# A change to a kernel

A Trainium2 kernel in raw Bass. Each change is traced through the code before it is run; then its result is given, and at the end why.

## The inputs

From the reference program:

~~~python
D_MODEL = 1024
BATCH = 1
SEQ = 512
DEPTH = 2
MLA_HEADS = 4
QK_NOPE_DIM = 128
QK_ROPE_DIM = 64
QK_HEAD_DIM = QK_NOPE_DIM + QK_ROPE_DIM
V_HEAD_DIM = 128
Q_LORA_RANK = 256
KV_LORA_RANK = 128
ROPE_THETA = 10000.0
SB_HEADS = 4
SB_HEAD_DIM = 128
D_FF = 2816
CONV_WIDTH = 3
BLOCK_Q = 128
SUB = 16
N_SUB = BLOCK_Q // SUB
EPS = 1e-6
N_MOD = 6
MLA_WIDTH = MLA_HEADS * V_HEAD_DIM
SB_WIDTH = SB_HEADS * SB_HEAD_DIM
IN_SPLITS = (Q_LORA_RANK, KV_LORA_RANK, QK_ROPE_DIM, SB_WIDTH, SB_WIDTH, SB_WIDTH, D_MODEL, D_MODEL)
D_IN = sum(IN_SPLITS)
IN_SPLIT_POINTS = [sum(IN_SPLITS[:i + 1]) for i in range(len(IN_SPLITS) - 1)]
CTX_LEN = 256
GRID_W = 64
N_MIXERS = 2
N_HEADS = 16
N_KV_HEADS = 4
HEAD_DIM = D_MODEL // N_HEADS
KV_GROUP = N_HEADS // N_KV_HEADS
ROPE_PAIRS_PER_AXIS = HEAD_DIM // 4
Q_BLOCK = 128
CONV_WIDTH_2 = 31
CONV_PAD = CONV_WIDTH_2 // 2
D_FF_2 = (((8 * D_MODEL + 2) // 3 + 255) // 256) * 256
N_CONV_LAYERS = (DEPTH + N_MIXERS - 1) // N_MIXERS
def setup_inputs(seed=0):
    out = dict(first_inputs(seed))
    for name, value in second_inputs(seed + 1).items():
        if name != "x":
            out[name + "_2"] = value
    return out
def setup_inputs(seed=0):
    import zlib
    import numpy as np
    out = dict(_drawn_inputs(seed))
    spreads = {}
    factors = {'g_norm1': 8.0,
     'b_in': 6.863,
     'g_q_lat': 8.0,
     'g_kv_lat': 8.0,
     'g_q_head': 8.0,
     'g_k_head': 8.0,
     'g_norm2': 6.708,
     'b_conv': 6.88,
     'conv_b_pw1_2': 64.0,
     'conv_b_dw_2': 200.0,
     'conv_ln_g_2': 23.632,
     'conv_ln_b_2': 64.0,
     'conv_b_pw2_2': 64.0,
     'attn_q_g_2': 64.0,
     'attn_k_g_2': 64.0,
     'ctx_2': 4.085,
     'c_ctx_2': 4.177,
     'b_mod_2': 8.0,
     'norm_g_2': 6.834,
     'conv_w_pw1_2': 2.775,
     'conv_w_dw_2': 2.767,
     'attn_wq_2': 2.731,
     'attn_wk_2': 2.722}
    for name, (base, spread) in spreads.items():
        noise = np.random.default_rng([zlib.crc32(name.encode()), seed]).standard_normal(out[name].shape)
        drawn = base * np.exp(spread * noise) if base else spread * noise
        out[name] = __import__('jax').numpy.asarray(drawn.astype(out[name].dtype))
    for name, factor in factors.items():
        out[name] = (out[name] * factor).astype(out[name].dtype)
    return out
~~~

## The kernel

This version passes the check below. Parts that the changes do not touch are left out, as marked.

~~~python
import math
import numpy as np
import concourse.bass as bass
from concourse import mybir
ALU = mybir.AluOpType
ACT = mybir.ActivationFunctionType
AX = mybir.AxisListType
F32 = mybir.dt.float32
F32R = mybir.dt.float32r
I32 = mybir.dt.int32
P = 128
EPS = 1e-6
# ... lines 13 to 15 left out
class Tally:
# ... lines 17 to 25 left out
    def mark(self, name, *event, by=1):
        self.raised[name] = self.raised.get(name, 0) + by
        assert (name, event) not in self.at, (name, event)
        self.at[name, event] = self.raised[name]
        return self.sems[name], by
    def ready(self, name, *event):
        if self.known is None:
            return self.sems[name], self.at.get((name, event), 1)
        return self.sems[name], self.known[name, event]
# ... lines 35 to 59 left out
def write(nc, a, out, tally):
    mark, ready = tally.mark, tally.ready
    _, SEQ, D = a["x"].shape
    CTX = a["ctx_2"].shape[1]
    DEPTH = a["w_in"].shape[0]
    KD = D // P
# ... lines 66 to 76 left out
    CUTS = np.cumsum([0, 256, 128, 64, 512, 512, 512, D, D]).tolist()
    C_QL, C_KV, C_KR, C_Q, C_K, C_V, C_GM, C_GS, _ = CUTS
# ... lines 79 to 87 left out
    RAW, WS, TM = 3, 3, 3
    raw = [sb(f"raw{i}", [8 * P]) for i in range(RAW)]
# ... lines 90 to 108 left out
    MOD = {(b, l): sb(f"mod{b}_{l}", [6 * KD, b]) for b in (1, 2) for l in range(DEPTH)}
    DER = {(b, l): sb(f"der{b}_{l}", [4 * KD, b]) for b in (1, 2) for l in range(DEPTH)}
    vec_at, vec_rows = {}, []
    def vector(name, src, n, dup=False):
# ... lines 113 to 140 left out
    VEC = sum(r[1] for r in vec_rows)
# ... lines 142 to 146 left out
    def const(name, lo=0, n=None):
# ... lines 148 to 166 left out
    pos_i = at("pos_i", 24, [SEQ], I32)
# ... lines 168 to 195 left out
    JT = [nc.alloc_sbuf_tensor_at(f"both_tmp{i}", [P, SPAN], F32, offset=int(kc_base + 3136 * i)) for i in range(TM)]
    TMP = {**{("one", i): x for i, x in enumerate(TB)}, **{("both", i): x for i, x in enumerate(JT)}}
    SL = [nc.alloc_sbuf_tensor_at(f"both_gate{i}", [P, BOTH], F32, offset=int(tmp_base + 4 * BOTH * i)) for i in range(2)]
    U = [at(f"U{i}", 3.25 * i, [SPAN + 2 * PAD]) for i in range(2)]
    CV = at("CV", 6.5, [KD, SPAN])
    late = [at(f"late{i}", 31 + 3.125 * i, [SPAN]) for i in range(2)]
    prod = [at(f"prod{i}", 37.25 + 3.125 * i, [SPAN]) for i in range(3)]
    diag = at("diag", 46.75, [PE_TAPS, P])
    F_GROUPS = [(lo, min(lo + 4, FC)) for lo in range(0, FC, 4)]
    gb_h, gb_l = at("gb_h", 0, [4, BOTH], F32R), at("gb_l", 12, [4, BOTH], F32R)
    YB = at("YB", 24, [KD, BOTH])
    vt_c = [at(f"vt_c{i}", 16 + i, [CTX]) for i in range(2)]
    KT = (SEQ + CTX) // P
    V_BLOCKS = ((0, 1), (1, 0), (3, 4), (4, 3))
    q_parts = at("q_parts", 0, [2 * KD, SEQ], F32R)
    k_hi, k_lo = at("k_hi", 32, [KVH, SEQ + CTX], F32R), at("k_lo", 44, [KVH, SEQ + CTX], F32R)
    v_hi, v_lo = at("v_hi", 56, [KT, KVH + 2, HD], F32R), at("v_lo", 65, [KT, KVH + 2, HD], F32R)
    heads_in = [at(f"heads_in{i}", 74 + 2 * i, [SEQ]) for i in range(3)] + [spare]
    p2 = [nc.alloc_sbuf_tensor_at(f"p2{i}", [P, SEQ + CTX], F32, offset=int(hl_base + 8 * KB + 3 * KB * i)) for i in range(2)]
    p2 += [at(f"p2{i}", 74 + 3 * (i - 2), [SEQ + CTX]) for i in (2, 3)]
    p2.append(nc.alloc_sbuf_tensor_at("p24", [P, SEQ + CTX], F32, offset=int(tmp_base)))
    rs2 = [small[:, 32 + i:33 + i] for i in range(5)]
    ri2 = [small[:, 40 + i:41 + i] for i in range(5)]
    pt2_hi = [nc.alloc_sbuf_tensor_at(f"pt2_hi{i}", [P, KT, 2 * P], F32R, offset=int(hl_base - (16 - 6 * i) * KB)) for i in range(2)]
    pt2_lo = [nc.alloc_sbuf_tensor_at(f"pt2_lo{i}", [P, KT, 2 * P], F32R, offset=int(hl_base - (4 - 6 * i) * KB)) for i in range(2)]
    y2_h, y2_l = (q_parts[:, :, :].rearrange("p (j e) n -> p j e n", e=2)[:, :, e, :] for e in range(2))
    Y2 = at("Y2", 32, [KD, SEQ])
    x_out = [at(f"x_out{i}", 24 + 4 * i, [D]) for i in range(QT)]
    mx = [small[:, i:i + 1] for i in range(3)]
    nm = [small[:, 8 + i:9 + i] for i in range(3)]
    rs = [small[:, 16 + i:17 + i] for i in range(3)]
    ri = [small[:, 24 + i:25 + i] for i in range(3)]
    PS = nc.alloc_psum_tensor("PS", [P, 8, 512], F32)
    pieces = [], []
    for row, n, src, dup in vec_rows:
        while n:
            k = min(n, P - row % P)
            o = stage[row % P:row % P + k, row // P, :]
            to = pieces[row >= P]
            if dup:
                to.extend([(o[:, 0:64], src), (o[:, 64:128], src)])
            else:
                to.append((o, src[0:k, :]))
                src = src[k:, :]
# ... lines 240 to 246 stand in the diff
    slabs, split_no, release = [], {}, {}
    def full(job):
        return ready("bank_full%d" % bank_of[job], *job)
    def free(job):
        return tally.sems["bank_free%d" % bank_of[job]], use_of[job]
    def fill(job):
        return mark("bank_full%d" % bank_of[job], *job)
    def empty(job):
        return tally.sems["bank_free%d" % bank_of[job]], 1
    def bank(job, n=SEQ):
        if n > SEQ:
            return banks2(job, n)
        return PS[:, bank_of[job], 0:n]
    def banks2(job, n):
        b = bank_of[job]
        return PS[:, b:b + 2, :].rearrange("p b n -> p (b n)")[:, 0:n]
    MOD_BLOCKS = 6 * D // MOD_COLS
    mod_units, mod_events, mods_at = [], [], {}
    sums_over = {}
    attention_jobs = ([("k2", "x", g) for g in range(KVH)] + [("v2", "x", i) for i in range(2)]
                      + [("q2", "x", j) for j in range(KD)])
    CTX_HEADS = KVH + 2
    def stream(job):
        tag = job[1]
        if not isinstance(tag, tuple):
            return "x"
        return tag[1][-1] if tag[0] == "post" else "c" if tag[-1] == "c" else "x"
    def h_of(tag):
        if tag[-1] != "c":
            return Hh, Hl
        return HC[0 if tag[0:2] == ("n", 1) else 56]
    def head_in(job):
        return heads_in[attention_jobs.index(job) % len(heads_in)]
    def head_in_free(job):
        return full(("turned", *job)) if job[0] == "v2" else ready("low_parts", job)
    WARM = 8
    def by_pool(key):
        return key[0] in BLOCK_1_SLABS or key[0:2] == ("dn", 1)
    def low_ready(key):
        return ready("w_low_pool" if by_pool(key) else "w_low", key)
    block_cm = nc.Block()
    block = block_cm.__enter__()
    NS = {"x": SEQ, "c": CTX}
    @block.tensor
    def _(pe):
        def begin(job, ring="work"):
# ... lines 293 to 298 left out
            else:
                b, size = {"stat": 6, "mod": 7}[ring], 1
# ... lines 301 to 308 left out
        def slab(key, src, k, w, kind="split"):
            slabs.append((key, src if isinstance(src, list) else [(0, w, src)], k, w, kind))
            split_no[key] = len(split_no)
            pe.wait_ge(*low_ready(key))
            i = split_no[key] % WS
# ... lines 314 to 328 left out
        def linear(job, key, src, n):
            begin(job)
            w = slab(key, k_p(src), KD, src.shape[1])
            tally.h_reader[0] = job
            gemm(job, w, Hh, Hl, n).then_inc(*fill(job))
            release[key] = full(job)
            mods()
        def both(job, w, i, cols, x, c, first, last, streams="xc"):
            b, wh, wl = bank_of[job], w[0][:, i, cols], w[1][:, i, cols]
            for o, src, one in ((PS[:, b, :], x, "x"), (PS[:, b + 1, 0:CTX], c, "c")):
                if one in streams:
                    mm = three(o, wh, wl, src[0], src[1], first, last)
            return mm
        def linear_both(job, src, c_tag, kind="split"):
# ... lines 343 to 350 left out
        def linear_pair_both(tag, *two):
# ... lines 352 to 359 left out
            for s, t in (("x", tag), ("c", c_tag)):
                for i in range(KD):
                    pe.wait_ge(*ready("h_low", t, i))
                    for (job, _, _), w in zip(two, ws):
# ... lines 364 to 368 left out
        def linear_pair(tag, n, *two):
# ... lines 370 to 375 left out
            for i in range(KD):
                pe.wait_ge(*ready("h_low", tag, i))
                for (job, _, _), w in zip(two, ws):
# ... lines 379 to 385 left out
        def stat(job, parts, n, matrix="ones"):
            for ev, lo, hi, first, final in parts:
                if first:
                    begin(job, "stat" if stream(job) == "x" else "mod")
                pe.wait_ge(*ready("squares", ev))
                i = len(tally.squares) % 2
                tally.squares.append(ev)
                mm = pe.matmul(bank(job, n), const(matrix)[lo:hi, :], SQ[i][lo:hi, 0:n], start=first, stop=final,
                               skip_group_check=True)
                if final:
                    mm.then_inc(*fill(job))
                    tally.square_free[ev] = lambda: full(job)
                else:
                    mm.then_inc(*mark("squares_used", ev))
                    tally.square_free[ev] = lambda ev=ev: ready("squares_used", ev)
        def norm_stat(tag, c, n):
            stat(("ss", tag), [((tag, c), 0, P, c == 0, c == KD - 1)], n)
            if c == KD - 1 and stream(("ss", tag)) == "x":
                keep_warm()
# ... lines 405 to 408 left out
        def keep_warm(count=WARM):
            b = turn_of["work"]
            turn_of["work"] = (b + 1) % 6
            if holder.get(b):
                pe.wait_ge(*free(holder[b]))
            holder[b] = None
            for _ in range(count):
                pe.matmul(PS[:, b, :], const("ident"), cst[:, 0:512], start=True, stop=True)
# ... lines 417 to 441 left out
        def mods():
            pace[0] += 1
            if queue and pace[0] % pace[1] == 0:
                what, block_of, r = queue.pop(0)
                if what == "rows":
                    pe.wait_ge(*ready("mod_w_in", block_of, r))
                    mm = mod_rows(block_of, r, mod_w)
                    if r == KD - 1:
                        mm.then_inc(*fill(("mod", *block_of)))
                        mod_events.append(("row", block_of, len(slabs) + 3))
                    else:
                        mm.then_inc(*mark("mod_w_used", block_of, r))
                    mod_units.append((block_of, r, len(slabs)))
                elif what == "turn":
                    mod_turn(block_of)
                    mod_events.append(("column", block_of, len(slabs) + 3))
        def load_x(s):
            n = NS[s]
            for c in range(KD):
                job = ("x_t", s, c)
                begin(job)
                if c == 0:
                    pe.wait_ge(*ready("x_in", s))
                for t in range(n // P):
                    mm = pe.transpose(bank(job)[:, t * P:(t + 1) * P], xin[s][:, t, c * P:(c + 1) * P], const("ident"))
                mm.then_inc(*fill(job))
# ... lines 468 to 478 left out
        def ffn_both():
            tag, w2 = ("f", 0, "x"), a["ffn_w2_2"][0]
            for lo, hi in F_GROUPS:
                for f in range(lo, hi):
# ... lines 483 to 488 left out
                for j in range(KD):
                    key = ("dn_both", lo, j - j % 2, "w")
                    if j % 2 == 0:
                        w = slab(key, k_p(w2[lo * P:hi * P, j * P:(j + 2) * P]), hi - lo, 2 * P)
                    job = ("dn_both", lo, j)
                    begin(job, "pair")
                    for f in range(lo, hi):
# ... lines 496 to 498 left out
                        mm = both(job, w, f - lo, slice(j % 2 * P, (j % 2 + 1) * P), (g[0][0], g[1][0]), (g[0][1], g[1][1]),
                                  f == lo, f == hi - 1)
                    mm.then_inc(*fill(job))
                    release[key] = full(job)
                    if hi == FC and j > 0:
                        norm_stats(("post", ("ffn", 0, "x")), j - 1)
            norm_stats(("post", ("ffn", 0, "x")), KD - 1)
        def down(name, w_src, half, n, stat_tag):
            for j in range(KD):
                job = (*name, half, j)
                begin(job)
                for p, (lo, hi) in enumerate(PARTS):
                    key = (*job, p)
                    w = slab(key, k_p(w_src[(half * FH + lo) * P:(half * FH + hi) * P, j * P:(j + 1) * P]), hi - lo, P)
                    if j == 0:
                        pe.wait_ge(*ready("g_low", *name, half * FH + hi - 1))
                    mm = gemm(job, w, g_h[:, lo:hi, :], g_l[:, lo:hi, :], n, start=p == 0, stop=p == 1)
                    if p == 0:
                        mm.then_inc(*mark("w_used", key))
                        release[key] = ready("w_used", key)
                        mods()
                mm.then_inc(*fill(job))
                release[key] = full(job)
# ... lines 522 to 526 left out
        def conv_both():
# ... lines 528 to 536 left out
            for c in range(KD):
                for s, ring in (("x", "stat"), ("c", "mod")):
# ... lines 539 to 545 left out
            keep_warm(4)
            for s in ("x", "c"):
                pre(("ln", s), NS[s])
# ... lines 549 to 567 left out
        def pre(tag, n):
            for c in range(KD):
                norm_stat(tag, c, n)
        def attention_inputs():
# ... lines 572 to 575 left out
            stat(("ss", *jobs[0]), [(jobs[0], 0, P, True, True)], SEQ, "blocks")
            for i in range(2, len(jobs) + 2):
                if i < len(jobs):
                    name, _, g = job = jobs[i]
# ... lines 580 to 586 left out
                if one < len(jobs):
# ... lines 588 to 590 left out
                    else:
                        stat(("ss", *jobs[one]), [(jobs[one], 0, P, True, True)], SEQ, "blocks")
                if 0 <= i - CTX_HEADS < KVH:
                    ctx_key_stat(i - CTX_HEADS)
                if jobs[two][0] != "v2":
                    name, _, g = jobs[two]
# ... lines 597 to 601 left out
        def ctx_key_stat(g):
            stat(("ss", "k2", "c", g), [(("k2", "c", g), 0, P, True, True)], CTX, "blocks")
# ... lines 604 to 611 left out
        def latents(l):
            w_in, tag = a["w_in"][l], ("n1", l)
# ... lines 614 to 618 left out
            stat(("ss", "kv", l), [(("kv", l), 0, P, True, True)], SEQ)
            stat(("ss", "ql", l), [(("ql", l, j), 0, P, j == 0, j == QL - 1) for j in range(QL)], SEQ)
            for j in range(HEADS):
                linear(("q", l, j), ("q", l, j), w_in[:, C_Q + j * P:C_Q + (j + 1) * P], SEQ)
        def up_latents(l):
            key = ("ukv", l)
            w = slab(key, a["w_ukv"][l].rearrange("p (k c) -> p k c", k=1), 1, 2 * HEADS * P)
# ... lines 626 to 640 left out
            release[key] = full(job)
            W = NOPE + ROPE
            for pair in range(2):
                key = ("uq", l, pair)
                src = k_p(a["w_uq"][l][:, pair * 2 * W:(pair + 1) * 2 * W])
                w = slab(key, [(0, P, src[:, :, 0:P]), (P, 2 * P, src[:, :, W:W + P]),
# ... lines 647 to 657 left out
                release[key] = full(job)
        def keys_and_head_stats(l):
            w_in, tag = a["w_in"][l], ("n1", l)
            for i in range(2 * HEADS):
# ... lines 662 to 670 left out
                stat(("ss", side, l, h), [((side + "n", l, h), 0, P, True, False),
# ... lines 672 to 679 left out
        def stick_breaking(l):
# ... lines 681 to 717 left out
            mods_at["stick", l] = len(slabs)
# ... lines 719 to 722 left out
        def mla(l):
# ... lines 724 to 742 left out
            def pv(n, h, i):
                job = ("ym", l, h)
                if i == 0:
                    begin(job, "stat")
# ... lines 747 to 761 left out
        def merge(l):
            w_in, tag = a["w_in"][l], ("n1", l)
            for p in range(KD // 2):
# ... lines 765 to 767 left out
                for b, w_src, yh, yl in (("bm", "w_branch_mla", yml_h, yml_l), ("bs", "w_branch_sb", ysb_h, ysb_l)):
                    key = (b, l, p)
                    w = slab(key, k_p(a[w_src][l][:, 2 * p * P:(2 * p + 2) * P]), HEADS, 2 * P)
# ... lines 771 to 776 left out
                    release[key] = full(job)
                    mods()
        def ffn_1(l):
            tag = ("n2", l)
            for half in range(2):
# ... lines 782 to 788 left out
                down(("dn", 1, l, "x"), a["w_down"][l], half, SEQ,
                     ("n1", l + 1) if l + 1 < DEPTH else ("n", 0, "x"))
                if l == 1 and half == 0:
                    mods_at["load c"] = len(slabs)
                    load_x("c")
# ... lines 794 to 822 left out
                    mm.then_inc(*fill(rest))
            def pv(u):
                h, half = u // 2, u % 2
                job, g = ("y2", h), h * KVH // G_HEADS
                if half == 0:
                    begin(job, "mod")
                pe.wait_ge(*free(("pt2", h, 2 * half + 1)))
                pe.wait_ge(*free(("pt2_ctx", u)))
                b0 = V_BLOCKS[g][h % 2]
                o = bank(job)[:, half * 2 * P:(half + 1) * 2 * P]
                for kb in range(KT):
                    vh, vl = (v[:, kb, b0:b0 + 2, :].rearrange("p b d -> p (b d)") for v in (v_hi, v_lo))
                    ph, pl = pt2_hi[u % 2][:, kb, :], pt2_lo[u % 2][:, kb, :]
                    pe.matmul(o, vh, ph, start=kb == 0, stop=False, skip_group_check=True)
                    pe.matmul(o, vh, pl, start=False, stop=False, skip_group_check=True)
                    mm = pe.matmul(o, vl, ph, start=False, stop=kb == KT - 1, skip_group_check=True)
                mm.then_inc(*(fill(job) if half == 1 else mark("pt2_used", u)))
            for n in range(len(tiles) + 7):
                if n < len(tiles):
                    scores(n, *tiles[n])
                if n >= 8 and n % 2 == 0:
                    pv((n - 8) // 2)
                if 0 <= n - 4 < len(tiles):
                    turn(n - 4, *tiles[n - 4])
            for j in range(KD):
                job = ("wo2", j)
                begin(job)
                w = slab(job, k_p(a["attn_wo_2"][0, :, j * P:(j + 1) * P]), KD, P)
                if j == 0:
                    pe.wait_ge(*free(("y2", G_HEADS - 1)))
                gemm(job, w, y2_h, y2_l, SEQ).then_inc(*fill(job))
                release[job] = full(job)
                if j > 0:
                    norm_stat(("post", ("att", "x")), j - 1, SEQ)
            norm_stat(("post", ("att", "x")), KD - 1, SEQ)
        def vec_columns(tiles, event):
            pe.wait_ge(*ready(event))
            for v0 in range(tiles[0], tiles[-1] + 1, 4):
                job = ("vec", v0)
                begin(job)
                for v in range(v0, min(v0 + 4, tiles[-1] + 1)):
                    rows = min(P, VEC - v * P)
                    mm = pe.transpose(bank(job)[:, (v - v0) * P:(v - v0) * P + rows], stage[0:rows, v, :],
                                      const("ident")[0:rows, 0:rows])
                mm.then_inc(*fill(job))
# ... lines 868 to 877 stand in the diff
        pe.wait_ge(*ready("c_act", 2))
        start_mods(1, 0, 2)
        for l in range(DEPTH):
            latents(l)
            up_latents(l)
            keys_and_head_stats(l)
            stick_breaking(l)
            mla(l)
            merge(l)
            if l == 0:
                start_mods(1, 1, 3)
            for j in range(KD):
                job = ("wo", l, j)
                begin(job)
                w = slab(job, k_p(a["w_out"][l][:, j * P:(j + 1) * P]), KD, P)
                if j == 0:
                    pe.wait_ge(*ready("merged_low", l, KD - 1))
                gemm(job, w, mg_h, mg_l, SEQ).then_inc(*fill(job))
                release[job] = full(job)
                mods()
                if j > 0:
                    norm_stat(("n2", l), j - 1, SEQ)
            norm_stat(("n2", l), KD - 1, SEQ)
            ffn_1(l)
            if l == 0:
                start_mods(2, 0, 2)
                start_mods(2, 1, 2)
        assert not queue, queue
        pre(("n", 0, "c"), CTX)
        conv_both()
        for s in ("x", "c"):
            pre(("f", 0, s), NS[s])
        ffn_both()
        for s in ("x", "c"):
            pre(("n", 1, s), NS[s])
        attention_inputs()
        gqa_attend()
        pre(("f", 1, "x"), SEQ)
        ffn_2(1, "x")
        for t in range(QT):
            for half in range(2):
                job = ("out_t", t, half)
                begin(job)
                if t == 0 and half == 0:
                    pe.wait_ge(*ready("x_new", ("ffn", 1, "x"), KD - 1))
# ... lines 923 to 926 left out
    def first_slab(tag):
        return {"n1": ("kv", tag[1]), "n2": ("up", tag[1], 0, 0), "f": ("up1", *tag[1:], 0), "ln": ("pw2", tag[1], 0),
                "n": (("pw1a", "k2")[tag[1]] if tag[0] == "n" else "", tag[-1], 0)}[tag[0]]
    def slabs_ahead(key, done):
        while done[0] <= min(split_no[key] + 2, len(slabs) - 1):
            yield slabs[done[0]][0], done[0] % WS
            done[0] += 1
    def halves(slab, src, dst):
        _, _, k, w, kind = slab
        if kind != "twice":
            return src[:, 0:k * w], dst[:, 0:k * w]
        return (src[:, 0:k * w].rearrange("p (k c) -> p k c", k=k).unsqueeze(2).broadcast_to([P, k, 2, w]),
                dst[:, 0:2 * k * w].rearrange("p (k e c) -> p k e c", k=k, e=2))
    @block.vector
    def _(dve):
        keys = [s[0] for s in slabs]
        done = [0]
        slab_of = {s[0]: s for s in slabs}
        number = {s[0]: i for i, s in enumerate(slabs)}
        chain_n = [0]
        last = {"mod_t": None}
# ... lines 948 to 955 left out
        def ahead(key):
            for k, i in slabs_ahead(key, done):
                mod_work(done[0])
                if by_pool(k):
                    continue
                src, high = halves(slab_of[k], raw[number[k] % RAW], Wh[i])
                _, low = halves(slab_of[k], raw[number[k] % RAW], Wl[i])
                dve.wait_ge(*ready("w_high", k))
                dve.tensor_tensor(low, src, high.bitcast(F32), ALU.subtract).then_inc(*mark("w_low", k))
        def mod_work(slab_n):
            while mod_events and mod_events[0][2] <= slab_n:
                what, block_of, _ = mod_events.pop(0)
# ... lines 968 to 971 left out
        def mod_row_out(block_of):
            job = ("mod", *block_of)
            dve.wait_ge(*full(job))
            if last["mod_t"]:
                dve.wait_ge(*full(last["mod_t"]))
            last["mod_t"] = ("mod_t", *block_of)
# ... lines 978 to 1016 left out
        def norm_to_h(tag, n, g, sh, gains=None, ring="one"):
            s = stream(("ss", tag))
            high, lo = h_of(tag)
            rstd(("ss", tag), n, D)
# ... lines 1021 to 1039 left out
        def mod_out(b, l):
# ... lines 1041 to 1045 left out
            for v, (lo, hi) in parts.items():
                for i, part, g, plus in (((0, 1, ("g1", l), True), (1, 4, ("g2", l), True)) if b == 1 else
                                         ((0, 1, 0, True), (1, 4, 2, True), (2, 2, 1, False), (3, 5, 3, False))):
                    if lo <= part < hi:
# ... lines 1050 to 1056 left out
        def low_of(o, hi, i, n, name, *event):
            tmp_free[i] = after(dve.tensor_tensor(o, TMP[i][:, 0:n], hi.bitcast(F32), ALU.subtract), name, *event)
        def post_norm(tag, n, src, gg, ring="one"):
            s = tag[-1]
            rstd(("ss", ("post", tag)), n, D)
# ... lines 1062 to 1080 left out
        def conv_both():
# ... lines 1082 to 1132 left out
            for s in ("x", "c"):
                tag, n, slot = ("ln", s), NS[s], {}
                high, lo = h_of(tag)
                rstd(("ss", tag), n, D)
# ... lines 1137 to 1150 left out
        def ffn_both():
            norms_to_h("f", 0)
            for lo, hi in F_GROUPS:
                for f in range(lo, hi):
# ... lines 1155 to 1211 left out
        def attention_inputs():
# ... lines 1213 to 1215 left out
            for i in range(len(jobs) + 3):
# ... lines 1217 to 1226 left out
                if 2 <= i < len(jobs) + 2 and jobs[i - 2][0] != "v2":
                    name, _, g = jobs[i - 2]
# ... lines 1229 to 1241 left out
        def low_parts(job):
            name, _, g = job
# ... lines 1244 to 1253 left out
        def head_norm(job, n):
            name, s, g = job
            x = head_in(job)[:, :] if s == "x" else k_ctx[:, g, :]
            rstd(("ss", *job), n, HD)
            sr["x"] = after(scaled(x, x, vec("q_g" if name == "q2" else "k_g"), n), "head_scaled", *job)
        def vec_columns(tiles):
            for v0 in range(tiles[0], tiles[-1] + 1, 4):
                job = ("vec", v0)
                lo, hi = v0 * P, min(v0 + 4, tiles[-1] + 1) * P
                hi = min(hi, VEC)
                dve.wait_ge(*full(job))
                dve.tensor_copy(vcols[:, lo:hi], bank(job, hi - lo)).then_inc(*empty(job))
# ... lines 1266 to 1275 left out
        dve.wait_ge(*ready("pos_in"))
        dve.wait_ge(*ready("const_in"))
        t = own(dve.tensor_copy(angle[:, :], pos_i[:, :]))
# ... lines 1279 to 1299 left out
        for l in range(DEPTH):
            norm_to_h(("n1", l), SEQ, lambda c: col(1, l, "x", 6, c), lambda c: col(1, l, "x", 0, c),
# ... lines 1302 to 1308 left out
            rstd(("ss", "kv", l), SEQ, P)
# ... lines 1310 to 1314 left out
            rstd(("ss", "ql", l), SEQ, QL * P)
# ... lines 1316 to 1328 left out
            for i in range(2 * HEADS):
# ... lines 1330 to 1334 left out
                rstd(("ss", side, l, h), SEQ, NOPE + ROPE)
# ... lines 1336 to 1345 left out
            for pair in range(0, HEADS, 2):
# ... lines 1347 to 1365 left out
                for h in heads:
                    for i, (lo, n) in enumerate(((0, 512), (off[1], 512), (off[2], 256))):
# ... lines 1368 to 1517 left out
    def _(act):
        keys = [s[0] for s in slabs]
        slab_of = {s[0]: s for s in slabs}
        number = {s[0]: i for i, s in enumerate(slabs)}
# ... lines 1522 to 1526 left out
        def ahead(key):
            for k, i in slabs_ahead(key, done):
                n = number[k]
                src, high = halves(slab_of[k], raw[n % RAW], Wh[i])
                act.wait_ge(*ready("raw_in%d" % (n % RAW), k))
                if done[0] >= WS:
                    act.wait_ge(*release[keys[done[0] - WS]])
                act.activation(high, src, ACT.Copy).then_inc(*mark("w_high", k))
# ... lines 1535 to 1548 left out
        def square(event, src, n, rows=slice(0, P)):
# ... lines 1550 to 1571 left out
        def norm_to_h(tag, n, sh, between=None):
            root(("ss", tag), n)
            if stream(("ss", tag)) == "x":
# ... lines 1575 to 1583 left out
        def norms_to_h(kind, l, ctx_ready):
            x, c = (kind, l, "x"), (kind, l, "c")
            what = 3 if kind == "f" else 0
            norm_to_h(x, SEQ, lambda j: col(2, l, "x", what, j), lambda: squares_of_x(c, CTX, ctx_ready))
            norm_to_h(c, CTX, lambda j: col(2, l, "c", what, j))
        def squares_of_x(tag, n, ready_of):
            for c in range(KD):
                act.wait_ge(*ready_of(c))
                square((tag, c), XS["c" if tag[-1] == "c" else "x"][:, c, 0:n], n)
        def conv_both():
            norms_to_h("n", 0, lambda c: free(("x_t", "c", c)))
# ... lines 1595 to 1625 left out
            for s in ("x", "c"):
# ... lines 1627 to 1629 left out
                root(("ss", ("ln", s)), NS[s])
# ... lines 1631 to 1644 left out
            for s in ("x", "c"):
                root(("ss", ("post", ("conv", s))), NS[s])
# ... lines 1647 to 1649 left out
        def ffn_both():
            norms_to_h("f", 0, lambda c: ready("x_new", ("conv", "c"), c))
            for lo, hi in F_GROUPS:
                for f in range(lo, hi):
# ... lines 1654 to 1663 left out
                for j in range(KD):
# ... lines 1665 to 1669 left out
                    elif hi == FC:
                        act.wait_ge(*free(job))
                        squares_of_y(("ffn", 0), j)
            for s in ("x", "c"):
                root(("ss", ("post", ("ffn", 0, s))), NS[s])
        def high_of(o, event, n, name, *e):
            act.activation(o, tb(event)[:, 0:n], ACT.Copy).then_inc(*mark(name, *e))
        def ffn_2(l, s):
# ... lines 1678 to 1700 left out
            root(("ss", ("post", ("ffn", l, s))), n)
        def attention_inputs():
            norms_to_h("n", 1, lambda c: ready("x_new", ("ffn", 0, "c"), c))
            jobs = attention_jobs
            for i in range(len(jobs) + 3):
                g = i - CTX_HEADS
                if 0 <= g < KVH:
                    square(("k2", "c", g), k_ctx[:, g, :], CTX)
                if i < len(jobs):
                    name, _, c = job = jobs[i]
                    ahead(job)
                    o = head_in(job)[:, :]
                    if i >= len(heads_in):
                        act.wait_ge(*head_in_free(jobs[i - len(heads_in)]))
                    if name != "q2":
                        act.wait_ge(*full(job))
                        act.activation(k_ctx[:, c, :] if name == "k2" else vt_c[c][:, :], bank(job, BOTH)[:, SEQ:], ACT.Copy)
                    evict(job, o, SEQ)
                    if name != "v2":
                        act.wait_ge(*free(job))
                        square(job, o, SEQ)
                if 1 <= i <= len(jobs):
                    if jobs[i - 1][0] != "v2":
                        root(("ss", *jobs[i - 1]), SEQ)
                    else:
                        c = jobs[i - 1][-1]
                        turned = ("turned", *jobs[i - 1])
                        act.wait_ge(*full(turned))
                        act.activation(v_hi[:, 0:QT, 3 * c:3 * c + 2, :],
                                       bank(turned).rearrange("p (t g d) -> p t g d", t=QT, g=2), ACT.Copy)\
                           .then_inc(*mark("v_high", c))
                if 0 <= g < KVH:
                    root(("ss", "k2", "c", g), CTX)
                if i >= 3 and jobs[i - 3][0] != "v2":
                    high_parts(jobs[i - 3])
        def high_parts(job):
            name, _, g = job
            src = head_in(job)
            act.wait_ge(*ready("rotated", ("swap2", name, g)))
            if name == "k2":
                i = act.activation(k_hi[:, g, 0:SEQ], src[:, :], ACT.Copy)
            else:
                for e in range(2):
                    i = act.activation(q_parts[e * HD:(e + 1) * HD, 2 * g + e, :], src[e * HD:(e + 1) * HD, :], ACT.Copy)
            i.then_inc(*mark("high_parts", job))
        for i, (o, src) in enumerate(pieces[0]):
            act.dma_start(o, src).then_inc(*mark("vec_in", *([i] if i + 1 < len(pieces[0]) else []), by=16))
        act.wait_ge(*ready("c_in"))
        for b in (1, 2):
            act.activation(cact[b][:, :, :], cvec[b][:, :, :].rearrange("p v k -> p k v"), ACT.Silu).then_inc(*mark("c_act", b))
        def load_x(s):
# ... lines 1752 to 1763 stand in the diff
            ahead(("kv", l))
            evict(("kv", l), kv[:, :], SEQ, ACT.Identity, b_in(C_KV))
            ahead(("kr", l))
            evict(("kr", l), kr0[:, :], SEQ, ACT.Identity, vec(("b_kr", l)))
            for j in range(QL):
                ahead(("ql", l, j))
                evict(("ql", l, j), ql[:, j, :], SEQ, ACT.Identity, b_in(C_QL + j * P))
            act.wait_ge(*free(("kv", l)))
            square(("kv", l), kv[:, :], SEQ)
            for j in range(QL):
                act.wait_ge(*free(("ql", l, j)))
                square(("ql", l, j), ql[:, j, :], SEQ)
            root(("ss", "kv", l), SEQ)
            def sb_query(j):
                ahead(("q", l, j))
                evict(("q", l, j), q_sb[:, j, :], SEQ, ACT.Identity, b_in(C_Q + j * P))
            act.wait_ge(*ready("kv_scaled", l))
            high_of(kv_h[:, :], ("kv", l), SEQ, "kv_high", l)
            sb_query(0)
            root(("ss", "ql", l), SEQ)
            sb_query(1)
            for j in range(QL):
                act.wait_ge(*ready("ql_scaled", l, j))
                high_of(ql_h[:, j, :], ("ql", l, j), SEQ, "ql_high", l, j)
                sb_query(2 + j)
            ahead(("ukv", l))
            for h in range(HEADS):
                evict(("kn", l, h), kn[:, h, :], SEQ)
            for pair in range(2):
                ahead(("uq", l, pair))
                for h in (2 * pair, 2 * pair + 1):
                    evict(("qn", l, h), qn[:, h, :], SEQ)
                evict(("qr", l, pair), qr[:, pair, :], SEQ)
            for i in range(2 * HEADS):
                side, h = ("k", "q")[i // HEADS], i % HEADS
                half = slice((h % 2) * ROPE, (h % 2 + 1) * ROPE)
                ahead((("k", l, i) if i < HEADS else ("v", l, i - HEADS)))
                act.wait_ge(*free((side + "n", l, h)))
                square((side + "n", l, h), (kn if side == "k" else qn)[:, h, :], SEQ)
                act.wait_ge(*free(("kr", l) if side == "k" else ("qr", l, h // 2)))
                square((side + "r", l, h), kr0[half, :] if side == "k" else qr[half, h // 2, :], SEQ, half)
                if i < HEADS:
                    evict(("k", l, i), k_sb[:, i, :], SEQ, ACT.Identity, b_in(C_K + i * P))
                else:
                    h = i - HEADS
# ... lines 1809 to 1811 left out
                root(("ss", side, l, h), SEQ)
# ... lines 1813 to 1851 left out
            for p in range(KD // 2):
                for j in (2 * p, 2 * p + 1):
                    for g, (name, c0) in enumerate((("gm", C_GM), ("gs", C_GS))):
# ... lines 1855 to 1869 left out
            for half in range(2):
# ... lines 1871 to 1886 left out
                for j in range(KD):
# ... lines 1888 to 1890 left out
                    if half == 1:
                        act.wait_ge(*free(job))
                        square((("n1", l + 1) if l + 1 < DEPTH else ("n", 0, "x"), j), X[:, j, :], SEQ)
                if l == 1 and half == 0:
                    load_x("c")
        conv_both()
        squares_of_x(("f", 0, "x"), SEQ, lambda c: ready("x_new", ("conv", "x"), c))
        ffn_both()
        squares_of_x(("n", 1, "x"), SEQ, lambda c: ready("x_new", ("ffn", 0, "x"), c))
# ... lines 1900 to 1933 left out
        root(("ss", ("post", ("att", "x"))), SEQ)
        squares_of_x(("f", 1, "x"), SEQ, lambda c: ready("x_new", ("att", "x"), c))
# ... lines 1936 to 1939 left out
    def _(pool):
        for i, (o, src) in enumerate(pieces[1]):
            pool.dma_start(o, src).then_inc(*mark("vec_in_rest", *([i] if i + 1 < len(pieces[1]) else []), by=16))
        for d, one in enumerate(slabs):
            if not by_pool(one[0]):
                break
            src, high = halves(one, raw[d % RAW], Wh[d % WS])
            _, low = halves(one, raw[d % RAW], Wl[d % WS])
            pool.wait_ge(*ready("w_high", one[0]))
            pool.tensor_tensor(low, src, high.bitcast(F32), ALU.subtract).then_inc(*mark("w_low_pool", one[0]))
        for j in range(KD):
            for k in range(LATE_SUMS):
                m = j * LATE_SUMS + k
                pool.wait_ge(*(ready("tap_product", j, k) if k < LATE_SUMS - 1 else free(("taps", j))))
                if k > 0:
                    pool.wait_ge(*ready("late_taps", j, k - 1))
                o = late[j % 2][:, :]
                pool.tensor_tensor(o, o, prod[m % 3][:, :], ALU.add).then_inc(*mark("late_taps", j, k))
        def own(inst, *event):
            inst.then_inc(*mark("ctx_parts", *event))
            return ready("ctx_parts", *event)
        pool.wait_ge(*ready("x_new", ("ffn", 0, "x"), KD - 1))
        pool.wait_ge(*ready("head_scaled", "k2", "c", KVH - 1))
        pool.wait_ge(*free(("turned", "v2", "c", 1)))
        k = own(pool.tensor_copy(k_hi[:, :, SEQ:], k_ctx[:, :, :]), "k")
        pool.wait_ge(*k)
        pool.tensor_tensor(k_lo[:, :, SEQ:], k_ctx[:, :, :], k_hi[:, :, SEQ:].bitcast(F32), ALU.subtract)
        for c in range(2):
            v = v_ctx[:, :, c * P:(c + 1) * P].rearrange("p t (g d) -> p t g d", g=2)
            for o, src in ((slice(3 * c, 3 * c + 2), v), (slice(3 * c + 2, 3 * c + 3), v[:, :, 0:1, :])):
                v_h = own(pool.tensor_copy(v_hi[:, QT:, o, :], src), "v", c, o.start)
                pool.wait_ge(*v_h)
                i = pool.tensor_tensor(v_lo[:, QT:, o, :], src, v_hi[:, QT:, o, :].bitcast(F32), ALU.subtract)
        own(i)
        for n in range(G_HEADS * QT):
            h, i = divmod(n, QT)
            pool.wait_ge(*ready("sum_inverse", n))
            pool.tensor_scalar(p2[n % 5][:, :], p2[n % 5][:, :], ri2[n % 5], None, ALU.mult)\
                .then_inc(*mark("p2_scaled", h, i))
    @block.sync
    def _(sp):
        def load_x(s):
            for t in range(NS[s] // P):
                last = t == NS[s] // P - 1
                sp.dma_start(xin[s][:, t, :], (a["x"] if s == "x" else a["ctx_2"])[0, t * P:(t + 1) * P, :])\
                  .then_inc(*mark("x_in", s, *([] if last else [t]), by=16))
        cv_in = lambda o, v: (o, v.rearrange("(p t) -> p t", t=KD))
        sp.dma_start(cst[:, :], cst_dram[:, :]).then_inc(*mark("const_in", by=16))
        loads = [cv_in(cvec[2][:, 0, :], a["c_2"][0]), cv_in(cvec[2][:, 1, :], a["c_ctx_2"]),
# ... lines 1989 to 2000 stand in the diff
                block_of, r, _ = unit = mod_units.pop(0)
                if before:
                    sp.wait_ge(*(full(("mod", *before[0])) if before[1] == KD - 1 else ready("mod_w_used", *before[0:2])))
                before = unit
                b, l, c0 = block_of[0], block_of[1], block_of[2] * MOD_COLS
                w_mod = (a["w_ada"] if b == 1 else a["w_mod_2"])[l, :, c0:c0 + MOD_COLS]
                sp.dma_start(mod_w[:, :], w_mod.rearrange("(p t) c -> p t c", t=KD)[:, r, :])\
                  .then_inc(*mark("mod_w_in", block_of, r, by=16))
            if key == ("up", DEPTH - 1, 0, 1):
                sp.wait_ge(*full(("wo", DEPTH - 1, KD - 1)))
                load_x("c")
            if key == ("up", DEPTH - 1, 0, 0):
                sp.wait_ge(*ready("rotated", ("swap", "q", DEPTH - 1, 1)))
                sp.dma_start(turnC[:, :], turn_dram[:, 0:SEQ]).then_inc(*mark("turn_in", 0, by=16))
# ... lines 2015 to 2024 stand in the diff
            sp.dma_start(out[0, t * P:(t + 1) * P, :], x_out[t][:, :]).then_inc(*mark("stored", t, by=16))
        sp.wait_ge(*ready("stored", QT - 1))
    block_cm.__exit__(None, None, None)
BLOCK_1_SLABS = set("kv kr ql q ukv uq k v gm gs bm bs wo up".split())
SIGNALS = """const_in vec_in vec_in_rest mod_w_in mod_w_used c_in pos_in x_in turn_in c_act angle sines
w_high w_low w_low_pool w_used squares squares_used stat_ln stat_y h_pre h_high h_low x_new
conv tap_product late_taps diag centred ln_pre
g_high g_low hidden gate conv_last rotated kr_scaled qr_scaled kv_scaled kv_high kv_low ql_scaled ql_high
ql_low minus_abs log_part log_terms stick_w ysb_high neg_max p_scaled pt_used ym_high merged merged_high
merged_low head_scaled high_parts low_parts ctx_parts v_high v_low pt2_high neg_max2 p2_scaled sum_inverse pt2_used y2_high stored dve_chain act_chain""".split()
NAMES = ("x c positions w_ada b_ada g_norm1 w_in b_in g_q_lat w_uq g_kv_lat w_ukv g_q_head g_k_head w_branch_mla "
         "w_branch_sb w_out g_norm2 w_up w_conv b_conv w_down c_2 ctx_2 c_ctx_2 w_mod_2 b_mod_2 norm_g_2 "
         "conv_w_pw1_2 conv_b_pw1_2 conv_w_dw_2 conv_b_dw_2 conv_ln_g_2 conv_ln_b_2 conv_w_pw2_2 conv_b_pw2_2 "
         "attn_wq_2 attn_wk_2 attn_wv_2 attn_wo_2 attn_q_g_2 attn_k_g_2 ffn_w1_2 ffn_w3_2 ffn_w2_2").split()
def kernel(**inputs):
    import concourse.bacc as bacc
    from concourse.bass_utils import run_bass_kernel_spmd
    arrays = {n: np.ascontiguousarray(inputs[n]) for n in NAMES}
    known = None
    for _ in range(2):
        nc = bacc.Bacc("TRN2", target_bir_lowering=False, num_devices=1)
        t = {n: nc.dram_tensor("in_" + n, v.shape, mybir.dt.from_np(v.dtype), kind="ExternalInput").ap()
             for n, v in arrays.items()}
        out = nc.dram_tensor("out", arrays["x"].shape, F32, kind="ExternalOutput").ap()
        tally = Tally(known)
        write(nc, t, out, tally)
        known = tally.at
    r = run_bass_kernel_spmd(nc, [{"in_" + n: v for n, v in arrays.items()}], core_ids=[0])
    return r.results[0]["out"]
~~~

## The check

Each version is built for the chip and then run in the instruction-level simulator with its race detector on. The run must end, and the outputs must be finite and agree with the reference within bounds. A version can fail by a data race, a semaphore race, a deadlock, NaN or inf, wrong values, a read of memory that it has not written, or a refusal by the build. The simulator fills memory that was never written with NaN and refuses most reads of bytes that still belong to an earlier tile.

## Change 1, to the kernel above

~~~diff
--- before.py
+++ after.py
@@ -240,7 +240,7 @@
             row, n = row + k, n - k
     for n in (["bank_full%d" % b for b in range(8)] + ["bank_free%d" % b for b in range(8)]
               + ["raw_in%d" % r for r in range(RAW)]
-              + ["w0_in%d" % i for i in range(4)] + SIGNALS):
+              + ["w0_in%d" % i for i in range(KD)] + SIGNALS):
         tally.sems[n] = nc.alloc_semaphore(n)
     bank_of, use_of, uses = tally.banks, {}, {}
     holder, turn_of = {}, {"work": 0}
@@ -868,10 +868,14 @@
         pe.wait_ge(*ready("const_in"))
         vec_columns(range(1), "vec_in")
         load_x("x")
-        pre(("n1", 0), SEQ)
         pe.wait_ge(*ready("c_act", 1))
         for r in range(KD):
-            pe.wait_ge(*ready("w0_in%d" % (r // 2), *([r] if r % 2 == 0 else [])))
+            if r == 2:
+                for c in range(KD):
+                    stat(("ss", ("n1", 0)), [((("n1", 0), c), 0, P, c == 0, c == KD - 1)], SEQ)
+            if r > 2:
+                keep_warm(2)
+            pe.wait_ge(*ready("w0_in%d" % r))
             mm = mod_rows((1, 0, 0), r, w0[r])
         mm.then_inc(*fill(("mod", 1, 0, 0)))
         mod_turn((1, 0, 0))
@@ -1752,12 +1756,11 @@
             n = NS[s]
             for c in range(KD):
                 evict(("x_t", s, c), XS[s][:, c, 0:n], n)
-        load_x("x")
-        ahead(keys[0])
-        squares_of_x(("n1", 0), SEQ, lambda c: free(("x_t", "x", c)))
         act.wait_ge(*ready("angle"))
         own(act.activation(turnC[:, :], angle[:, :], ACT.Sin, scale=0.5))
         act.activation(turnS[:, :], angle[:, :], ACT.Sin).then_inc(*mark("sines"))
+        load_x("x")
+        squares_of_x(("n1", 0), SEQ, lambda c: free(("x_t", "x", c)))
         for l in range(DEPTH):
             b_in = lambda c: vec(("b_in", l), c // P) if c < C_KR else vec(("b_rest", l), (c - C_Q) // P)
             norm_to_h(("n1", l), SEQ, lambda c: col(1, l, "x", 0, c))
@@ -1989,12 +1992,19 @@
                  cv_in(cvec[1][:, 0, :], a["c"][0])]
         for i, (o, src) in enumerate(loads):
             sp.dma_start(o, src).then_inc(*mark("c_in", *([] if i == 2 else [i]), by=16))
+        sp.dma_start(pos_i[:, :], a["positions"][0:1, :].broadcast_to([P, SEQ])).then_inc(*mark("pos_in", by=16))
+        load_x("x")
+        def load_slab(n, src, k, w, key):
+            o = raw[n % RAW][:, 0:k * w].rearrange("p (k c) -> p k c", k=k)
+            for lo, hi, piece in src:
+                last = [] if hi == w else [lo]
+                sp.dma_start(o[:, :, lo:hi], piece).then_inc(*mark("raw_in%d" % (n % RAW), key, *last, by=16))
         for r in range(KD):
+            if r == KD - 1:
+                for n, (key, src, k, w, _) in enumerate(slabs[0:2]):
+                    load_slab(n, src, k, w, key)
             sp.dma_start(w0[r][:, :], a["w_ada"][0, :, 0:FIRST].rearrange("(p t) c -> p t c", t=KD)[:, r, :])\
-              .then_inc(*mark("w0_in%d" % (r // 2), *([r] if r % 2 == 0 else []), by=16))
-            if r == 1:
-                load_x("x")
-        sp.dma_start(pos_i[:, :], a["positions"][0:1, :].broadcast_to([P, SEQ])).then_inc(*mark("pos_in", by=16))
+              .then_inc(*mark("w0_in%d" % r, by=16))
         before = None
         for n, (key, src, k, w, kind) in enumerate(slabs):
             while mod_units and n >= (before[2] + 5 if before else 4):
@@ -2015,10 +2025,8 @@
                 sp.dma_start(turnS[:, :], turn_dram[:, SEQ:2 * SEQ]).then_inc(*mark("turn_in", by=16))
             if n >= RAW:
                 sp.wait_ge(*low_ready(slabs[n - RAW][0]))
-            o = raw[n % RAW][:, 0:k * w].rearrange("p (k c) -> p k c", k=k)
-            for lo, hi, piece in src:
-                last = [] if hi == w else [lo]
-                sp.dma_start(o[:, :, lo:hi], piece).then_inc(*mark("raw_in%d" % (n % RAW), key, *last, by=16))
+            if n >= 2:
+                load_slab(n, src, k, w, key)
         for t in range(QT):
             for half in range(2):
                 sp.wait_ge(*free(("out_t", t, half)))
~~~

### Trace

1. The diff, in order.
 - Semaphores: `w0_in` grows from 4 names to KD = 1024/128 = 8.
 - PE: `pre(("n1", 0), SEQ)` goes. Its `stat` calls move inside the `mod_rows` loop at r == 2, with `keep_warm(2)` for r = 3..7 and one wait `w0_in{r}` per row.
 - ACT: both Sin activations (read `angle`, write `turnC`, `turnS`) move ahead of `load_x("x")` and the squares. `ahead(keys[0])` goes.
 - SP, prologue: `pos_i` and x load before the eight `w0`; slabs 0 and 1 load before `w0[7]`.
 - SP, slab loop: it loads only for n >= 2, through `load_slab`.

2. Semaphore names. 16 bank names, 3 `raw_in`, 8 `w0_in`, plus SIGNALS, which is under a hundred words. That is well below 256. Each `w0_in{r}` has one DMA, `mark("w0_in%d" % r, by=16)`, event (). The PE's `ready("w0_in%d" % r)` has the same empty event, so it waits for 16. The old pairing put two DMAs on one semaphore; now each has its own. The Trainium skill on DMA says that only the full 16 means the data landed, and 16 here can come only from that row's DMA. Closed.

3. Are the moved stats the same stats? `norm_stat` called `stat(("ss", tag), [((tag, c), 0, P, c == 0, c == KD - 1)], n)`. The new call has tag = ("n1", 0), n = SEQ and identical tuples. `stream(("ss", ("n1", 0)))`: tag[0] is "n1" and tag[-1] is 0, so it gives "x", ring "stat", bank 6. c = 0 calls `begin`; c = 7 has final and fills the bank. Events c = 0..6 mark `squares_used`; the ACT's `squares_of_x` uses events (("n1", 0), c) in the same order. Only the `keep_warm()` after c = 7 is absent, and it carries no data. Closed.

4. Does accumulation survive the interleaving? The modulation rows r = 0, 1 run, then eight stat matmuls, then r = 2, and so on. `begin` maps "stat" to 6 and "mod" to 7, one bank each. The interior of `mod_rows` is left out; job ("mod", 1, 0, 0) has the ring of that name available. The PSUM page states that a start clears bits only in the output's bank and quadrants, so a start in bank 6 or in banks 0..5 leaves bank 7's running sum alone.

5. `keep_warm(2)` in the work ring. The vec job takes bank 0; `x_t` c = 0..7 take 1, 2, 3, 4, 5, 0, 1, 2; the turn is then 3. r = 3 takes bank 3 and waits for `free` of x_t c = 2; r = 4 takes bank 4 (c = 3); r = 5 bank 5 (c = 4); r = 6 bank 0 (c = 5); r = 7 bank 1 (c = 6). Could a wait be unmet, or an eviction still be reading? Each holder is an `x_t` job that the ACT evicts in `load_x`, and `pe.wait_ge(*free(holder[b]))` stands before the dummy matmuls. The holder becomes None, and the next `begin` finds a bank whose only later writers were on the PE itself, in program order. Turn ends at 2, whose holder x_t c = 7 stays recorded. Closed.

6. Is there a cycle PE–ACT–DVE? The PE at r == 2 waits for `squares`; the ACT gives squares only after `angle`; `angle` comes from the DVE after `pos_in` and `const_in`. SP issues both of those DMAs without waiting. If the DVE waited for the modulation row before `angle`, the chain would close on itself. The printed DVE text shows `wait_ge(*ready("pos_in"))`, then `const_in`, then the angle conversion; ten lines just before are left out and so are the lines up to the layer loop. The printed lines show no such dependence. The first `vec_columns` needs only PE work that precedes `load_x`, and its `vec_in` DMAs are first on the ACT. `c_act` for b = 1 is also raised before the ACT's angle wait. No cycle is visible.

7. Middle trip of the squares: c = 2 needs SQ[0] returned through `squares_used` of c = 0, which the PE raises after `w0_in0` and `w0_in1`. SP issues those without a wait. The PE's seventh transposition job reuses bank 1 after the ACT evicts c = 0, which also follows only from angle. The chain moves.

8. Removed `ahead(keys[0])`. The next call is `ahead(first_slab(tag))` inside `norm_to_h`, with tag = ("n1", 0). `first_slab` names ("kv", l) as the first slab for "n1", so done runs 0, 1, 2, all below WS = 3 and with no release wait. Pool then gets its three `w_high`. Does something between need slab 0? SP at n = 3 waits for `low_ready(slabs[0])`, hence now for the `ahead` inside the ACT's `norm_to_h`. That needs the stats at r == 2, which follow `w0_in0` and `w0_in1`, not `mod_w`; the `w0` DMAs are all ahead of this wait on SP. The first `mod_units` load starts at n >= 4 and serves `start_mods`, after `mod_turn((1, 0, 0))`. `ahead(("kr", l))` follows the kv eviction and can take slab 3 with its release, full(kv). It drains.

9. Slab loads. n = 0 and n = 1 go to raw[0], raw[1] before `w0[7]`; the loop skips them and n = 2 goes to raw[2]. n = 3 returns to raw[0] behind `low_ready(slabs[0])`. Each key is marked once, and the per-buffer semaphore order 0, 3, 6 is unchanged. `slabs` is filled by the PE body, traced earlier. None of the loop's special keys is slab 0 or 1. The old code also loaded the first three slabs without waiting for any reader of `w0`, so raw and w0 are disjoint memory. Closed.

10. Moved writes to memory. `pos_i` and `xin` were both loaded before without a wait between them; issue order gives no completion order, so their exchange adds no overlap. The two Sin writes are the real change: they used to follow the eviction of all `x_t`, thus the PE's reading of `xin`. Could `turnC` or `turnS` share bytes with xin["x"]? Their addresses are left out. Both live on for rotations in later layers, and SP later loads them from `turn_dram` with no wait on x staging. Nothing printed puts them there. `sines` simply rises earlier, after `angle` as before; the Sin pair's own ordering is untouched.

11. Weighing. No certain fault emerges: counts, banks and event names agree. The riskiest new access is the Sin write while `xin` is still arriving; the printed lines give it no shared bytes. Next is the ACT's angle wait ahead of `load_x("x")` and the squares; SP's waitless `pos_i` DMA and the DVE's printed waits close it. The forecast is a pass, with remaining doubt in left-out addresses and in the DVE lines before the angle.

Verdict before the run: it passes the check (chance of passing: 86 in 100).

### Result

The version passed the check. It also gave the right result on a Trainium2 chip.

## Why change 1 passed

A near version failed with a semaphore race:

~~~text
SemaphoreRace: PE (I-206) waits for semaphore $119 w0_in0 >= 16, which can be met by SP (I-27716) (incremented it to 16) and also by SP (I-27717) (incremented it to 32): on hardware the wait may pass after either.
~~~

From that version to this one:

~~~diff
--- before.py
+++ after.py
@@ -241,5 +241,5 @@
     for n in (["bank_full%d" % b for b in range(8)] + ["bank_free%d" % b for b in range(8)]
               + ["raw_in%d" % r for r in range(RAW)]
-              + ["w0_in%d" % i for i in range(4)] + SIGNALS):
+              + ["w0_in%d" % i for i in range(KD)] + SIGNALS):
         tally.sems[n] = nc.alloc_semaphore(n)
     bank_of, use_of, uses = tally.banks, {}, {}
@@ -876,5 +876,5 @@
             if r > 2:
                 keep_warm(2)
-            pe.wait_ge(*ready("w0_in%d" % (r // 2), *([r] if r % 2 == 0 else [])))
+            pe.wait_ge(*ready("w0_in%d" % r))
             mm = mod_rows((1, 0, 0), r, w0[r])
         mm.then_inc(*fill(("mod", 1, 0, 0)))
@@ -2005,5 +2005,5 @@
                     load_slab(n, src, k, w, key)
             sp.dma_start(w0[r][:, :], a["w_ada"][0, :, 0:FIRST].rearrange("(p t) c -> p t c", t=KD)[:, r, :])\
-              .then_inc(*mark("w0_in%d" % (r // 2), *([r] if r % 2 == 0 else []), by=16))
+              .then_inc(*mark("w0_in%d" % r, by=16))
         before = None
         for n, (key, src, k, w, kind) in enumerate(slabs):
~~~

The place most easily broken is the wait before each `mod_rows` on row r. It holds because `mark("w0_in%d" % r, by=16)` gives each row DMA its own semaphore, and the PE waits with `ready("w0_in%d" % r)`. Only one increment can bring that semaphore to 16.

The near version kept the pairing `r // 2`. The message names it: PE I-206 waits for `w0_in0 >= 16`, which SP I-27716 (to 16) or I-27717 (to 32) can meet. By the pairing these are likely rows 0 and 1. The rule comes from the message; the Trainium skill on DMA agrees that two DMAs in flight sharing one semaphore can satisfy a wait early.

The pairing also stood in the passing kernel. What protected it there is likely the order. `pre(("n1", 0), SEQ)` came before the first row wait and needs ACT's squares. ACT ran `ahead(keys[0])` before those squares, and so waited for slab 0, which SP issued after every `w0` DMA. Issue order alone does not put both increments in the past, so this remains an inference. The change moves the stats to `r == 2`, drops `ahead(keys[0])` and loads x before `w0`, so no printed wait of the PE before r = 0 depends on a DMA that SP issues after rows 0 and 1. The skill warns that completion is not FIFO per issuing engine, so separate semaphores are the firmer guard.

The trace in hindsight. The forecast was right. Step 2 decided it: each `w0_in{r}` has one DMA, so 16 has one source.

Step 2 did not ask what had made the old pairing safe, and step 11 ranked the Sin write above the semaphores, though the near version broke at the latter. The names of step 2 recount to 16 + 3 + 8 + 71 = 98, below 256.

Steps 4, 6 and 10 rested partly on left-out lines: the body of `mod_rows`, the DVE code before `angle`, and the addresses of `turnC` and `turnS`. The pass shows no deadlock and no reported overlap there. The chip run gave the right result too, which does not by itself exclude a rare race.

To carry over. When a change moves waits or reorders DMAs, check each semaphore shared by two DMAs for what orders its increments: one that a wait does not count is safe when it is ordered after that wait, or after the increments that the wait counted. Where neither order holds, an intermediate count such as 16 of 32 does not identify one DMA.
